# Buffer placement for the kept expert rows at the tail of the routed-expert phase

A Trainium2 kernel in Tile, reviewed for correctness before it was run.

## The reference

~~~python
import math
import jax, jax.numpy as jnp
from jax import lax
import numpy as np
D_MODEL = 1024
BATCH = 1
SEQ = 512
DEPTH = 1
MEM_LEN = 256
CHUNK = 128
A_GROUPS = 8
A_WIDTH = D_MODEL
A_GROUP_DIM = A_WIDTH // A_GROUPS
SB_HEADS = 8
SB_HEAD_DIM = D_MODEL // SB_HEADS
SB_WIDTH = SB_HEADS * SB_HEAD_DIM
Q_BLOCK = 128
MEM_HEADS = 4
MEM_HEAD_DIM = 128
MEM_WIDTH = MEM_HEADS * MEM_HEAD_DIM
N_EXPERTS = 64
TOP_K = 8
N_GROUPS = 8
TOPK_GROUPS = 4
EXPERT_HIDDEN = 256
SHARED_HIDDEN = 256
ROUTED_SCALE = 2.5
MOE_BLOCK = 256
LN_EPS = 1e-5
ALPHA = (2 * DEPTH) ** 0.25
BETA = (8 * DEPTH) ** -0.25
IN_WIDTH = 2 * A_WIDTH + 3 * SB_WIDTH + 2 * D_MODEL
kernel_name = "hybrid_gmlp_stickbreak_mem_moe_deepnorm"
def layer_norm(x, g, b):
    xf = x.astype(jnp.float32)
    mu = jnp.mean(xf, axis=-1, keepdims=True)
    var = jnp.mean(jnp.square(xf - mu), axis=-1, keepdims=True)
    y = (xf - mu) * lax.rsqrt(var + LN_EPS) * g.astype(jnp.float32) + b.astype(jnp.float32)
    return y.astype(x.dtype)
def chunk_gmlp(u, v, ln_g, ln_b, w_s, b_s):
    bsz, seq, _ = u.shape
    n_chunks = seq // CHUNK
    v = layer_norm(v, ln_g, ln_b).reshape(bsz, n_chunks, CHUNK, A_GROUPS, A_GROUP_DIM)
    w = jnp.tril(w_s)
    mixed = jnp.einsum('gts,bcsgd->bctgd', w, v) + b_s.T[None, None, :, :, None]
    return u * mixed.reshape(bsz, seq, A_WIDTH)
def stick_breaking_attention(q, k, v):
    seq = q.shape[1]
    scale = SB_HEAD_DIM ** -0.5
    outs = []
    for i in range(seq // Q_BLOCK):
        q0 = i * Q_BLOCK
        kend = q0 + Q_BLOCK
        qb = q[:, q0:kend]
        kb = k[:, :kend]
        vb = v[:, :kend]
        z = jnp.einsum('bqhd,bkhd->bhqk', qb, kb,
                       preferred_element_type=jnp.float32) * scale
        t_pos = q0 + jnp.arange(Q_BLOCK)
        s_pos = jnp.arange(kend)
        mask = s_pos[None, :] < t_pos[:, None]
        log_stay = jnp.where(mask, jax.nn.log_sigmoid(-z), 0.0)
        log_w = jax.nn.log_sigmoid(z) + lax.cumsum(log_stay, axis=3, reverse=True) - log_stay
        a = jnp.where(mask, jnp.exp(log_w), 0.0)
        outs.append(jnp.einsum('bhqk,bkhd->bqhd', a.astype(v.dtype), vb))
    return jnp.concatenate(outs, axis=1)
def memory_attention(x, mem, w_q, w_kv, w_o):
    bsz, seq, _ = x.shape
    q = (x @ w_q).reshape(bsz, seq, MEM_HEADS, MEM_HEAD_DIM)
    k, v = jnp.split(mem @ w_kv, 2, axis=-1)
    k = k.reshape(bsz, MEM_LEN, MEM_HEADS, MEM_HEAD_DIM)
    v = v.reshape(bsz, MEM_LEN, MEM_HEADS, MEM_HEAD_DIM)
    logits = jnp.einsum('bqhd,bmhd->bhqm', q, k,
                        preferred_element_type=jnp.float32) * (MEM_HEAD_DIM ** -0.5)
    p = jax.nn.softmax(logits, axis=-1).astype(v.dtype)
    o = jnp.einsum('bhqm,bmhd->bqhd', p, v).reshape(bsz, seq, MEM_WIDTH)
    return o @ w_o
def swiglu(x, w_gate, w_up, w_down):
    return (jax.nn.silu(x @ w_gate) * (x @ w_up)) @ w_down
def route(xf, w_router, e_bias):
    n_tok = xf.shape[0]
    scores = jax.nn.sigmoid(xf.astype(jnp.float32) @ w_router.astype(jnp.float32))
    sel = scores + e_bias.astype(jnp.float32)[None, :]
    grouped = sel.reshape(n_tok, N_GROUPS, N_EXPERTS // N_GROUPS)
    group_score = jnp.sum(lax.top_k(grouped, 2)[0], axis=-1)
    _, gidx = lax.top_k(group_score, TOPK_GROUPS)
    gmask = jnp.any(gidx[:, :, None] == jnp.arange(N_GROUPS)[None, None, :], axis=1)
    emask = jnp.repeat(gmask, N_EXPERTS // N_GROUPS, axis=1)
    sel = jnp.where(emask, sel, -jnp.inf)
    _, idx = lax.top_k(sel, TOP_K)
    w = jnp.take_along_axis(scores, idx, axis=1)
    w = w / jnp.sum(w, axis=-1, keepdims=True) * ROUTED_SCALE
    return idx, w
def routed_experts(xf, idx, gate_w, w_gate, w_up, w_down):
    n_tok, d = xf.shape
    n_assign = n_tok * TOP_K
    flat_e = idx.reshape(-1).astype(jnp.int32)
    flat_tok = jnp.repeat(jnp.arange(n_tok, dtype=jnp.int32), TOP_K)
    flat_w = gate_w.reshape(-1)
    order = jnp.argsort(flat_e)
    e_sorted = flat_e[order]
    tok_sorted = flat_tok[order]
    w_sorted = flat_w[order]
    counts = jnp.bincount(flat_e, length=N_EXPERTS).astype(jnp.int32)
    start = jnp.cumsum(counts) - counts
    padded = (counts + MOE_BLOCK - 1) // MOE_BLOCK * MOE_BLOCK
    pad_end = jnp.cumsum(padded)
    pad_start = pad_end - padded
    dest = pad_start[e_sorted] + (jnp.arange(n_assign, dtype=jnp.int32) - start[e_sorted])
    n_blocks = -(-n_assign // MOE_BLOCK) + N_EXPERTS
    n_rows = n_blocks * MOE_BLOCK
    row_tok = jnp.full((n_rows,), n_tok, jnp.int32).at[dest].set(tok_sorted)
    row_w = jnp.zeros((n_rows,), xf.dtype).at[dest].set(w_sorted.astype(xf.dtype))
    block_start = jnp.arange(n_blocks, dtype=jnp.int32) * MOE_BLOCK
    block_e = jnp.minimum(jnp.searchsorted(pad_end, block_start, side='right'),
                          N_EXPERTS - 1).astype(jnp.int32)
    x_pad = jnp.concatenate([xf, jnp.zeros((1, d), xf.dtype)], axis=0)
    def block_fn(args):
        toks, e = args
        xb = x_pad[toks]
        return swiglu(xb, w_gate[e], w_up[e], w_down[e])
    yb = lax.map(block_fn, (row_tok.reshape(n_blocks, MOE_BLOCK), block_e))
    y = yb.reshape(n_rows, d) * row_w[:, None]
    return jax.ops.segment_sum(y, row_tok, num_segments=n_tok + 1)[:n_tok]
def setup_inputs(seed: int = 0) -> dict:
    key = jax.random.key(seed)
    ks = jax.random.split(key, 32)
    f32 = jnp.float32
    def nrm(k, shape, scale):
        return jax.random.normal(k, shape, f32) * scale
    return {
        "x": nrm(ks[0], (BATCH, SEQ, D_MODEL), 1.0),
        "mem": nrm(ks[1], (BATCH, MEM_LEN, D_MODEL), 1.0),
        "ln_in_g": 1.0 + nrm(ks[2], (D_MODEL,), 0.02),
        "ln_in_b": nrm(ks[3], (D_MODEL,), 0.02),
        "w_in": nrm(ks[4], (DEPTH, D_MODEL, IN_WIDTH), D_MODEL ** -0.5),
        "b_in": nrm(ks[5], (DEPTH, IN_WIDTH), 0.02),
        "ln_v_g": 1.0 + nrm(ks[6], (DEPTH, A_WIDTH), 0.02),
        "ln_v_b": nrm(ks[7], (DEPTH, A_WIDTH), 0.02),
        "w_spatial": nrm(ks[8], (DEPTH, A_GROUPS, CHUNK, CHUNK), CHUNK ** -0.5),
        "b_spatial": 1.0 + nrm(ks[9], (DEPTH, A_GROUPS, CHUNK), 0.02),
        "w_out": nrm(ks[10], (DEPTH, D_MODEL, D_MODEL), BETA * D_MODEL ** -0.5),
        "ln1_g": 1.0 + nrm(ks[11], (DEPTH, D_MODEL), 0.02),
        "ln1_b": nrm(ks[12], (DEPTH, D_MODEL), 0.02),
        "w_mem_q": nrm(ks[13], (DEPTH, D_MODEL, MEM_WIDTH), D_MODEL ** -0.5),
        "w_mem_kv": nrm(ks[14], (DEPTH, D_MODEL, 2 * MEM_WIDTH), D_MODEL ** -0.5),
        "w_mem_o": nrm(ks[15], (DEPTH, MEM_WIDTH, D_MODEL), BETA * MEM_WIDTH ** -0.5),
        "ln2_g": 1.0 + nrm(ks[16], (DEPTH, D_MODEL), 0.02),
        "ln2_b": nrm(ks[17], (DEPTH, D_MODEL), 0.02),
        "w_router": nrm(ks[18], (DEPTH, D_MODEL, N_EXPERTS), D_MODEL ** -0.5),
        "router_bias": nrm(ks[19], (DEPTH, N_EXPERTS), 0.01),
        "w_exp_gate": nrm(ks[20], (DEPTH, N_EXPERTS, D_MODEL, EXPERT_HIDDEN), D_MODEL ** -0.5),
        "w_exp_up": nrm(ks[21], (DEPTH, N_EXPERTS, D_MODEL, EXPERT_HIDDEN), D_MODEL ** -0.5),
        "w_exp_down": nrm(ks[22], (DEPTH, N_EXPERTS, EXPERT_HIDDEN, D_MODEL), BETA * EXPERT_HIDDEN ** -0.5),
        "w_sh_gate": nrm(ks[23], (DEPTH, D_MODEL, SHARED_HIDDEN), D_MODEL ** -0.5),
        "w_sh_up": nrm(ks[24], (DEPTH, D_MODEL, SHARED_HIDDEN), D_MODEL ** -0.5),
        "w_sh_down": nrm(ks[25], (DEPTH, SHARED_HIDDEN, D_MODEL), BETA * SHARED_HIDDEN ** -0.5),
        "ln3_g": 1.0 + nrm(ks[26], (DEPTH, D_MODEL), 0.02),
        "ln3_b": nrm(ks[27], (DEPTH, D_MODEL), 0.02),
    }
def reference(x, mem, ln_in_g, ln_in_b, w_in, b_in, ln_v_g, ln_v_b, w_spatial, b_spatial,
              w_out, ln1_g, ln1_b, w_mem_q, w_mem_kv, w_mem_o, ln2_g, ln2_b,
              w_router, router_bias, w_exp_gate, w_exp_up, w_exp_down,
              w_sh_gate, w_sh_up, w_sh_down, ln3_g, ln3_b):
    bsz, seq, d = x.shape
    split_at = [A_WIDTH, 2 * A_WIDTH,
                2 * A_WIDTH + SB_WIDTH,
                2 * A_WIDTH + 2 * SB_WIDTH,
                2 * A_WIDTH + 3 * SB_WIDTH,
                2 * A_WIDTH + 3 * SB_WIDTH + D_MODEL]
    x = layer_norm(x, ln_in_g, ln_in_b)
    for l in range(DEPTH):
        proj = x @ w_in[l] + b_in[l]
        u_a, v_a, q_b, k_b, v_b, g_a, g_b = jnp.split(proj, split_at, axis=-1)
        y_a = chunk_gmlp(jax.nn.gelu(u_a, approximate=False), jax.nn.gelu(v_a, approximate=False),
                         ln_v_g[l], ln_v_b[l], w_spatial[l], b_spatial[l])
        heads = (bsz, seq, SB_HEADS, SB_HEAD_DIM)
        y_b = stick_breaking_attention(q_b.reshape(heads), k_b.reshape(heads),
                                       v_b.reshape(heads)).reshape(bsz, seq, SB_WIDTH)
        merged = jax.nn.sigmoid(g_a) * y_a + jax.nn.sigmoid(g_b) * y_b
        x = layer_norm(ALPHA * x + merged @ w_out[l], ln1_g[l], ln1_b[l])
        m = memory_attention(x, mem, w_mem_q[l], w_mem_kv[l], w_mem_o[l])
        x = layer_norm(ALPHA * x + m, ln2_g[l], ln2_b[l])
        xf = x.reshape(bsz * seq, d)
        idx, gate_w = route(xf, w_router[l], router_bias[l])
        moe = swiglu(xf, w_sh_gate[l], w_sh_up[l], w_sh_down[l]) + \
            routed_experts(xf, idx, gate_w, w_exp_gate[l], w_exp_up[l], w_exp_down[l])
        x = layer_norm(ALPHA * x + moe.reshape(bsz, seq, d), ln3_g[l], ln3_b[l])
    return x
_drawn_inputs = setup_inputs
def setup_inputs(seed=0):
    import zlib
    import numpy as np
    out = dict(_drawn_inputs(seed))
    spreads = {}
    factors = {'ln_v_g': 3.783, 'ln_v_b': 4.184, 'b_spatial': 4.178, 'ln3_g': 2.801, 'ln3_b': 3.118}
    for name, (base, spread) in spreads.items():
        noise = np.random.default_rng([zlib.crc32(name.encode()), seed]).standard_normal(out[name].shape)
        drawn = base * np.exp(spread * noise) if base else spread * noise
        out[name] = __import__('jax').numpy.asarray(drawn.astype(out[name].dtype))
    for name, factor in factors.items():
        out[name] = (out[name] * factor).astype(out[name].dtype)
    return out
~~~

## The kernel before

This version deadlocked:

~~~text
DeadlockException: Deadlock detected!
Tile wraw_12522 (needed by I-12368, BassTileLoopBlock from kernel.py::884) is waiting for a slot of tag 'w2' of pool 'wr' (bufs=1); all of that tag's slots are held by wraw_12207.
If the tiles on a line above must be live at the same time, raise bufs= for their tag or give some of them another tag.
  line 956, in kernel: with tile.TileContext(nc) as tc:
~~~

Parts that the change does not touch are left out, as marked.

~~~python
from contextlib import ExitStack
from itertools import chain
import concourse.bass as bass
import concourse.tile as tile
from concourse import mybir
from concourse.masks import make_identity
from concourse._compat import with_exitstack
FT = mybir.dt.float32
FR = mybir.dt.float32r
BF = mybir.dt.bfloat16
I32 = mybir.dt.int32
AF = mybir.ActivationFunctionType
OP = mybir.AluOpType
PSUM = bass.MemoryType.PSUM
DRAM = bass.MemoryType.DRAM
T = 512
D = 1024
KC = 8
NCH = 4
H = 8
MH = 4
ML = 256
NE = 64
EH = 256
ALPHA = 2.0 ** 0.25
EPS = 1e-5
SCALE = 128.0 ** -0.5
NEG = -1e30
RA, RP, RX = 3, 7, 10
XT = ("x01", "x23", "t01")
@with_exitstack
def decoder_layer(ctx: ExitStack, tc: tile.TileContext, I, out, dbg=None):
    nc = tc.nc
    dbg = dbg or {}
    cp = ctx.enter_context(tc.tile_pool(name="cp", bufs=1, reuse_waits="tile"))
    wq = ctx.enter_context(tc.tile_pool(name="wq", bufs=4, reuse_waits="tile"))
    pp = ctx.enter_context(tc.tile_pool(name="pp", bufs=1, space=PSUM))
    dp = ctx.enter_context(tc.tile_pool(name="dp", bufs=1, space=DRAM))
    sm = ctx.enter_context(tc.tile_pool(name="sm", bufs=4, reuse_waits="tile"))
    wr = ctx.enter_context(tc.tile_pool(name="wr", bufs=1, reuse_waits="tile"))
    ring = Ring(wr, 4)
    xx = ctx.enter_context(tc.tile_pool(name="xx", bufs=1, reuse_waits="tile"))
    xl = ctx.enter_context(tc.tile_pool(name="xl", bufs=1, reuse_waits="tile"))
    xp_ctx = ctx.enter_context(ExitStack())
    xp = xp_ctx.enter_context(tc.tile_pool(name="xp", bufs=1, reuse_waits="tile"))
    x2d = dp.tile([T, D], FT, name="x2d")
    accs = [dp.tile([T, D], FT, name="acc%d" % i) for i in range(2)]
    x2dv = x2d.rearrange("(c t) d -> t c d", t=128)
    accv = [a.rearrange("(c t) d -> t c d", t=128) for a in accs]
    def row_pair(name, tag):
        t = xx.tile([128, 2, D], FT, name=name, tag=tag)
        return [t[:, i] for i in range(2)]
    def accps(i=None):
        return pp.tile([128, 512], FT, name="acc", tag="a", bufs=4)
    def trps():
        return pp.tile([128, 512], FT, name="trp", tag="b", bufs=2)
    def zps():
        return pp.tile([128, 512], FT, name="zp", tag="c", bufs=2)
    idf = cp.tile([128, 128], FT, name="idf")
    make_identity(nc, idf)
    mhalf = cp.tile([128, 80], FT, name="mhalf")[:, 0:1]
    nc.vector.memset(mhalf, -0.5)
    def bcast(src, n):
        return bass.AP(tensor=src.tensor, offset=src.offset, ap=[[0, 128], [1, n]])
    def split(hi, lo, src):
        return nc.scalar.copy(hi, src), nc.vector.tensor_sub(lo, src, hi.bitcast(FT))
    def mm3(ps, s, m, start, stop):
        nc.tensor.matmul(ps, s[0], m[0], start=start, stop=False)
        nc.tensor.matmul(ps, s[0], m[1], start=False, stop=False)
        nc.tensor.matmul(ps, s[1], m[0], start=False, stop=stop)
    def wpieces(view, K, N):
# ... lines 72 to 74 left out
        for k0 in range(0, K, per):
            raw.append(ring.tile([128, per, N]))
            nc.sync.dma_start(raw[-1], view[:, k0:k0 + per])
        for k0, r in zip(range(0, K, per), raw):
            for k1 in range(0, per, kk):
                hi = wq.tile([128, kk, N], FR, name="whi", tag="h")
                lo = wq.tile([128, kk, N], FR, name="wlo", tag="l")
                split(hi, lo, r[:, k1:k1 + kk])
                for j in range(kk):
                    yield k0 + k1 + j, (hi[:, j], lo[:, j])
    def resident(view, K, N):
        return [w for _, w in wpieces(view, K, N)]
# ... lines 87 to 91 left out
    def centred(dst, src, g):
        st = sm.tile([128, 2, 6], FT, name="st", tag="st")
        for j in range(2):
            nc.vector.bn_stats(st[:, j], src[:, j * 512:(j + 1) * 512])
        mv = sm.tile([128, 2], FT, name="mv", tag="mv")
        nc.vector.bn_aggr(mv, st)
        rs = sm.tile([128, 1], FT, name="rs", tag="rs")
# ... lines 99 to 105 left out
    xTh = xp.tile([128, KC, T], FR, name="xTh", tag="xTh")
    xTl = xl.tile([128, KC, T], FR, name="xTl", tag="xTl")
    X = row_pair("X01", "x01") + row_pair("X23", "x23")
# ... lines 109 to 112 left out
    def norm_in(c, gb, junk):
        nm = sm.tile([128, 1], FT, name="nm", tag="nm")
# ... lines 115 to 117 left out
    def residual_norm(c, sums, gb, junk):
        nm = sm.tile([128, 1], FT, name="nm", tag="nm")
        nc.vector.tensor_scalar(nm, sums[:, c, 0:1], sums[:, c, 1:2], -1.0 / D, op0=OP.add, op1=OP.mult)
        return norm_tail(c, nm, gb, junk)
    def norm_tail(c, nm, gb, junk):
        sq = sm.tile([128, 1], FT, name="sq", tag="sq")
# ... lines 124 to 132 left out
    def xm(k):
        return xTh[:, k], xTl[:, k]
    def transpose_split(hi, lo, src, c):
        sv = src.rearrange("t (p k) -> t k p", k=KC)
        for k0 in range(0, KC, 4):
# ... lines 138 to 140 left out
            sl = (slice(None), slice(k0, k0 + 4), slice(c * 128, (c + 1) * 128))
            last = split(hi[sl], lo[sl], ps)
        return last
    Kf = xx.tile([128, MH, ML], FT, name="Kf", tag="t2")
    Vf = xx.tile([128, 2, 512], FT, name="Vf", tag="t3")
    xv = I["x"][0].rearrange("(c t) d -> t c d", t=128)
    with tc.tile_pool(name="pk", bufs=1, reuse_waits="tile") as pk:
        mth = pk.tile([128, KC, ML], FR, name="mth")
        mtl = pk.tile([128, KC, ML], FR, name="mtl")
        mts = []
        w_kv = I["w_mem_kv"][0].rearrange("(p k) n -> p k n", k=KC)
        for c in range(2):
            mt = pk.tile([128, D], FT, name="mt", tag="mt", bufs=2)
# ... lines 154 to 163 left out
        junk = pk.tile([128, D], FT, name="junk")
        brow = pk.tile([56, 128], FT, name="brow")
# ... lines 166 to 176 left out
        bcol = cp.tile([128, 56], FT, name="bcol")
# ... lines 178 to 205 left out
    nmask = cp.tile([128, 128], FT, name="nmask")
# ... lines 207 to 209 left out
    ones = cp.tile([128, 1], FT, name="ones")
    nc.vector.memset(ones, 1.0)
    yp_ctx = ctx.enter_context(ExitStack())
    yq = yp_ctx.enter_context(tc.tile_pool(name="yq", bufs=1, reuse_waits="tile"))
    Y = [yq.tile([128, T], FT, name="Y%d" % h, tag="y%d" % h) for h in range(H)]
    with tc.tile_pool(name="pb", bufs=1, reuse_waits="tile") as pb:
        ATh = pb.tile([128, NCH, T], FR, name="ATh")
        ATl = pb.tile([128, NCH, T], FR, name="ATl")
        nc.vector.memset(ATh[:, 3, 256:384].bitcast(FT), 0.0)
        nc.vector.memset(ATl[:, 3, 256:384].bitcast(FT), 0.0)
        def fm_split(tag, base, dst):
            def evac(j, ps):
                hi = pb.tile([128, T], FR, name=tag + "h", tag=tag + "h", bufs=2)
                lo = pb.tile([128, T], FR, name=tag + "l", tag=tag + "l", bufs=2)
                b = bcol[:, base + j:base + j + 1]
                nc.scalar.activation(hi, ps, AF.Identity, bias=b)
                nc.vector.scalar_tensor_tensor(lo, ps, b, hi.bitcast(FT), op0=OP.add, op1=OP.subtract)
                dst.append((hi, lo))
            return evac
        def attend(h, q, k, v):
            for i in range(NCH):
# ... lines 231 to 236 left out
                be = pb.tile([128, T], FT, name="be", tag="be", bufs=2)
                sy = pb.tile([128, T + 1], FT, name="sy", tag="sy", bufs=1)
                qq = pb.tile([128, T], FT, name="qq", tag="qq", bufs=1)
# ... lines 240 to 255 left out
        for hp in range(H // 2):
# ... lines 257 to 260 left out
            vh = pb.tile([128, NCH, 256], FR, name="vh", tag="vh")
            vl = pb.tile([128, NCH, 256], FR, name="vl", tag="vl")
            bvb = pb.tile([128, 256], FT, name="bvb", tag="bvb", bufs=2)
# ... lines 264 to 276 left out
    up = up_ctx.enter_context(tc.tile_pool(name="up", bufs=1, reuse_waits="tile"))
    U = [up.tile([128, T], FT, name="U%d" % h, tag="u%d" % h) for h in range(H)]
    with tc.tile_pool(name="pa", bufs=1, reuse_waits="tile") as pa:
        V = pa.tile([128, NCH, D], FT, name="V")
        bva = pa.tile([128, D], FT, name="bva")
        nc.scalar.dma_start(bva, bcast(I["b_in"][0, D:2 * D], D))
        bsp = pa.tile([128, H, 128], FT, name="bsp")
        nc.scalar.dma_start(bsp.rearrange("p g t -> p (g t)"), bcast(I["b_spatial"][0], D))
        wsp = pa.tile([128, H, 128], FT, name="wsp")
# ... lines 286 to 300 left out
        wT = pa.tile([128, H, 128], FT, name="wT")
# ... lines 302 to 313 left out
        for g in range(H):
# ... lines 315 to 318 left out
            tm = pa.tile([128, NCH, 128], FT, name="tm", tag="tm", bufs=2)
# ... lines 320 to 322 left out
    w2x = ctx.enter_context(tc.tile_pool(name="w2x", bufs=1, side="right", reuse_waits="tile"))
    kv_ctx = ctx.enter_context(ExitStack())
    kvp = kv_ctx.enter_context(tc.tile_pool(name="kvp", bufs=1, side="right", reuse_waits="tile"))
    KTh = kvp.tile([128, MH, ML], FR, name="KTh")
    KTl = kvp.tile([128, MH, ML], FR, name="KTl")
    Vl = kvp.tile([128, 2, 512], FR, name="Vl")
    with tc.tile_pool(name="pm", bufs=1, reuse_waits="tile") as pm:
        gb1 = ln_load(I["ln1_g"], I["ln1_b"])
        M = []
        def ga_block(n0):
            def evac(j, ps):
                h = n0 // 128 + j
                sg = pm.tile([128, T], FT, name="sg", tag="sg", bufs=2)
# ... lines 336 to 338 left out
                M.append((up.tile([128, T], FR, name="Mh%d" % h, tag="u%d" % h),
                          yq.tile([128, T], FR, name="Ml%d" % h, tag="y%d" % h)))
# ... lines 341 to 347 left out
        Vh = xx.tile([128, 2, 512], FR, name="Vh", tag="t2")
        split(Vh, Vl, Vf)
        w_out = I["w_out"][0].rearrange("(k p) n -> p k n", p=128)
        sums = pm.tile([128, NCH, 2], FT, name="sums")
        junk = pm.tile([128, D], BF, name="junk")
# ... lines 353 to 370 left out
    if "x1" in dbg:
        [nc.sync.dma_start(dbg["x1"][c * 128:(c + 1) * 128], X[c]) for c in range(NCH)]
    ring.add(w2x, 2)
    rp_ctx = ctx.enter_context(ExitStack())
    rt = rp_ctx.enter_context(tc.tile_pool(name="rt", bufs=1, reuse_waits="tile"))
    iota1 = cp.tile([128, 128], FT, name="iota1")
# ... lines 377 to 380 left out
    posm = cp.tile([128, NCH, NE], FT, name="posm")
    PL = 5
    pay = cp.tile([128, NCH, NE, PL], BF, name="pay")
    cnt = cp.tile([128, NE], FT, name="cnt")
    wroh = rt.tile([128, KC, NE], FR, name="wroh")
    wrol = rt.tile([128, KC, NE], FR, name="wrol")
    rb = rt.tile([128, NE], FT, name="rb")
    nc.scalar.dma_start(rb, bcast(I["router_bias"], NE))
    before = rt.tile([128, 128], BF, name="before")
# ... lines 390 to 392 left out
    onesb = rt.tile([128, 128], BF, name="onesb")
# ... lines 394 to 398 left out
    Mb = rt.tile([128, NCH, NE], BF, name="Mb")
    W = rt.tile([128, NCH, NE], FT, name="W")
    G12 = rt.tile([128, NCH, 12], FT, name="G12")
    nc.vector.memset(G12, NEG)
    g8 = rt.tile([128, NCH, 8], FT, name="g8")
    def scores(c0):
# ... lines 405 to 408 left out
        lTs = rt.tile([NE, 256], FT, name="lTs")
# ... lines 410 to 413 left out
        sc = rt.tile([128, 2, NE], FT, name="sc")
        nc.scalar.activation(sc, lg, AF.Sigmoid)
        return sc
    def choose(c0, sc):
        cc = slice(c0, c0 + 2)
        se = rt.tile([128, 2, NE], FT, name="se")
        nc.vector.tensor_tensor(se, sc, rb[:, None, :].to_broadcast([128, 2, NE]), op=OP.add)
        m8 = rt.tile([128, 2, 8, 8], FT, name="m8")
# ... lines 422 to 428 left out
        gr = rt.tile([128, 2, 12], FT, name="gr")
        for i in range(2):
            nc.vector.match_replace(gr[:, i], g8[:, c0 + i], G12[:, c0 + i], -NEG)
        gk = rt.tile([128, 2, 8], FT, name="gk")
# ... lines 433 to 436 left out
        t8 = rt.tile([128, 2, 8], FT, name="t8")
        su = rt.tile([128, 2], FT, name="su2")
# ... lines 439 to 452 left out
    with tc.tile_pool(name="pc", bufs=1, reuse_waits="tile") as pc:
        gb2 = ln_load(I["ln2_g"], I["ln2_b"])
        wro = pc.tile([128, KC, NE], FT, name="wro")
        nc.scalar.dma_start(wro, I["w_router"][0].rearrange("(p k) n -> p k n", k=KC))
        split(wroh, wrol, wro)
        sums = pc.tile([128, NCH, 2], FT, name="sums")
        junk = pc.tile([128, D], BF, name="junk")
        QTh = pc.tile([128, MH, T], FR, name="QTh")
        QTl = pc.tile([128, MH, T], FR, name="QTl")
# ... lines 462 to 472 left out
        def softmax(hf, h):
            exs = []
            for c in range(2):
# ... lines 476 to 478 left out
                mx = sm.tile([128, 1], FT, name="mx", tag="mx")
                nc.vector.tensor_reduce(out=mx, in_=zp[:, 0:ML], op=OP.min, axis=mybir.AxisListType.X)
                ex = pc.tile([128, ML], FT, name="ex", tag="ex", bufs=3)
                su = sm.tile([128, 1], FT, name="su", tag="su")
                nc.scalar.activation(ex, zp[:, 0:ML], AF.Exp, scale=-1.0, bias=mx, accum_out=su)
                nc.vector.reciprocal(su, su)
                nc.vector.tensor_scalar(ex, ex, su, None, op0=OP.mult)
                exs.append(ex)
            return exs
        def weights_T(exs):
            PTh = pc.tile([128, 2, 256], FR, name="PTh", tag="PTh", bufs=2)
            PTl = pc.tile([128, 2, 256], FR, name="PTl", tag="PTl", bufs=2)
            ps = trps().rearrange("p (j t) -> p j t", j=2)
            for c in range(2):
                for j in range(2):
                    nc.tensor.transpose(ps[:, j, c * 128:(c + 1) * 128], exs[c][:, j * 128:(j + 1) * 128], idf)
            split(PTh, PTl, ps)
            return PTh, PTl
        def values(hf, h, P):
            hs = slice(hf * 256, (hf + 1) * 256)
            op = accps()[:, 0:256]
            ds_ = slice(h * 128, (h + 1) * 128)
            for j in range(2):
                mm3(op, (Vh[:, j, ds_], Vl[:, j, ds_]), (P[0][:, j], P[1][:, j]), j == 0, j == 1)
            split(QTh[:, h, hs], QTl[:, h, hs], op)
        def mem_o(c, n0):
            cs = slice(c * 128, (c + 1) * 128)
            ps = accps()
            for k in range(MH):
                w = (wo[k][0][:, n0:n0 + 512], wo[k][1][:, n0:n0 + 512])
                mm3(ps, (QTh[:, k, cs], QTl[:, k, cs]), w, k == 0, k == MH - 1)
            residual(c, n0, ps, sums)
        def norm(c):
            last = residual_norm(c, sums, gb2, junk)
            nc.scalar.dma_start(x2dv[:, c], X[c])
            return last
        def finish(c):
            last = transpose_split(xTh, xTl, X[c], c)
            ax = pc.tile([128, D], FT, name="ax", tag="ax", bufs=1)
            nc.scalar.activation(ax, X[c], AF.Copy, scale=ALPHA)
            nc.scalar.dma_start(accv[0][:, c], ax)
            return last
        for j in range(MH - 1):
            mem_q(0, j)
        fill = [lambda j=j: mem_q(1, j) for j in range(MH)]
        wo = []
        def load_wo():
            wo.extend(resident(I["w_mem_o"][0].rearrange("(k p) n -> p k n", p=128), MH, D))
        fill2 = [lambda: mem_o(0, 0), lambda: (mem_o(0, 512), norm(0)),
                 lambda: mem_o(1, 0), lambda: (mem_o(1, 512), norm(1))]
        fill += fill2
        heads = [(hf, h) for hf in range(2) for h in range(MH)]
        z = softmax(*heads[0])
        mem_q(0, MH - 1)
        for i, (hf, h) in enumerate(heads):
            P = weights_T(z)
            if i + 1 < len(heads):
                z = softmax(*heads[i + 1])
            fill[i]()
            values(hf, h, P)
            if i == MH - 1:
                load_wo()
        finish(0)
        mem_o(2, 0)
        mem_o(2, 512)
        norm(2)
        finish(1)
        mem_o(3, 0)
        mem_o(3, 512)
        norm(3)
        finish(2)
        sc = scores(0)
        last = finish(3)
        with tc.issue_after(last[1].ins):
            choose(0, sc)
        choose(2, scores(2))
    if "x2" in dbg:
        [nc.sync.dma_start(dbg["x2"][c * 128:(c + 1) * 128], X[c]) for c in range(NCH)]
    if "W" in dbg:
        nc.sync.dma_start(dbg["W"].rearrange("(c t) e -> t c e", t=128), W)
    pps = zps()
    for c in range(NCH):
        o = pps[:, c * NE:(c + 1) * NE]
        nc.tensor.matmul(o, before, Mb[:, c], start=True, stop=c == 0)
        for cc in range(c):
            nc.tensor.matmul(o, onesb, Mb[:, cc], start=False, stop=cc == c - 1)
    nc.vector.scalar_tensor_tensor(posm, pps[:, 0:NCH * NE].rearrange("p (c e) -> p c e", c=NCH), 1.0, Mb,
                                   op0=OP.add, op1=OP.mult)
    cps = zps()
    for c in range(NCH):
        nc.tensor.matmul(cps[:, 0:NE], onesb, Mb[:, c], start=c == 0, stop=c == NCH - 1)
    nc.vector.tensor_copy(cnt, cps[:, 0:NE])
    def shared(between):
        with tc.tile_pool(name="sh", bufs=1, reuse_waits="tile") as sh:
            HTh = sh.tile([128, 2, T], FR, name="HTh")
            HTl = sh.tile([128, 2, T], FR, name="HTl")
            wsg = resident(I["w_sh_gate"][0].rearrange("(p k) n -> p k n", k=KC), KC, EH)
            wsu = resident(I["w_sh_up"][0].rearrange("(p k) n -> p k n", k=KC), KC, EH)
            for hf in range(2):
                hs = slice(hf * 256, (hf + 1) * 256)
                for j in range(2):
                    js = slice(j * 128, (j + 1) * 128)
                    pg, pu = accps()[:, 0:256], accps()[:, 0:256]
                    for w, ps in ((wsg, pg), (wsu, pu)):
                        for k in range(KC):
                            mm3(ps, (w[k][0][:, js], w[k][1][:, js]), (xTh[:, k, hs], xTl[:, k, hs]),
                                k == 0, k == KC - 1)
                    SG = sh.tile([128, 256], FT, name="SG", tag="SG", bufs=2)
                    nc.scalar.activation(SG, pg, AF.Silu)
                    nc.vector.tensor_tensor(SG, SG, pu, op=OP.mult)
                    split(HTh[:, j, hs], HTl[:, j, hs], SG)
            between()
            stage = xp.tile([128, NCH, D], FT, name="stage", tag="xTh")
            wsd = ring.tile([128, 2, D])
            nc.sync.dma_start(wsd, I["w_sh_down"][0].rearrange("(k p) n -> p k n", p=128))
            for n0 in (0, 512):
                hi = wq.tile([128, 2, 512], FR, name="shi", tag="h")
                lo = wq.tile([128, 2, 512], FR, name="slo", tag="l")
                split(hi, lo, wsd[:, :, n0:n0 + 512])
                for c in range(NCH):
                    cs = slice(c * 128, (c + 1) * 128)
                    ps = accps()
                    for k in range(2):
                        mm3(ps, (HTh[:, k, cs], HTl[:, k, cs]), (hi[:, k], lo[:, k]), k == 0, k == 1)
                    nc.scalar.copy(stage[:, c, n0:n0 + 512], ps)
                    if n0:
                        nc.scalar.dma_start(accv[1][:, c], stage[:, c])
    kv_ctx.close()
    w2a = ctx.enter_context(tc.tile_pool(name="w2a", bufs=1, side="right", reuse_waits="tile"))
    ea = ctx.enter_context(tc.tile_pool(name="ea", bufs=2, side="right", reuse_waits="tile"))
    late = []
    mark = [None]
    xgs = []
    for i in range(4):
        t = ea.tile([128, D], FT, name="xg%d" % i, tag="xg%d" % i, bufs=1)
        nc.gpsimd.memset(t, 0.0)
        xgs.append(t)
    def gather(idx):
        xg = xgs.pop(0)
        nc.gpsimd.indirect_dma_start(out=xg, out_offset=None, in_=x2d,
                                     in_offset=bass.IndirectOffsetOnAxis(ap=idx, axis=0),
                                     bounds_check=T - 1, oob_is_err=False)
        return xg
    def load_gu(gate_v, up_v):
        halves = []
        for k0 in (0, 4):
            t = ring.tile([128, 2, 4, EH])
            for j, v in enumerate((gate_v, up_v)):
                nc.sync.dma_start(t[:, j], v[:, k0:k0 + 4])
            halves.append(t)
        return halves
    def load_d(down_v):
        t = ring.tile([128, 2, D])
        nc.sync.dma_start(t, down_v)
        return t
    def block_x(xg, slot):
        xb = late[1][:, slot]
        transpose_split(xb[:, :, 0], xb[:, :, 1], xg, 0)
        xgs.append(xg)
    def block_up(wgu, slot, half, hp):
        x = late[1][:, slot]
        for k0 in range(4 * half, 4 * half + 4, 2):
            hi = wq.tile([128, 2, 2, EH], FR, name="ehi", tag="h")
            lo = wq.tile([128, 2, 2, EH], FR, name="elo", tag="l")
            split(hi, lo, wgu[half][:, :, k0 - 4 * half:k0 - 4 * half + 2].rearrange("p g k n -> p k g n"))
            for j in range(2):
                k = k0 + j
                m = (hi[:, j].rearrange("p g n -> p (g n)"), lo[:, j].rearrange("p g n -> p (g n)"))
                mm3(hp, (x[:, k, 0], x[:, k, 1]), m, k == 0, k == KC - 1)
    def block_h(hp, gate):
        hh = late[0].tile([128, EH], FT, name="hh", tag="hh")
        nc.scalar.activation(hh, hp[:, 0:EH], AF.Silu)
        mark[0] = nc.vector.scalar_tensor_tensor(hh, hp[:, EH:2 * EH], gate, hh, op0=OP.mult, op1=OP.mult)
        hv = hh.rearrange("t (p k) -> t k p", k=2)
        hps = zps().rearrange("p (k t) -> p k t", k=4)
        for k in range(2):
            nc.tensor.transpose(hps[:, k], hv[:, k], idf)
        hth = late[0].tile([128, 2, 128], FR, name="hth", tag="hth")
        htl = late[0].tile([128, 2, 128], FR, name="htl", tag="htl")
        split(hth, htl, hps[:, 0:2])
        return hth, htl
    def down_split(wd):
        w = []
        for k in range(2):
            hi = wq.tile([128, D], FR, name="dhi", tag="h")
            lo = wq.tile([128, D], FR, name="dlo", tag="l")
            split(hi, lo, wd[:, k])
            w.append((hi, lo))
        return w
    def down(w, h):
        yps = [accps(), accps()]
        for k in range(2):
            for j in range(2):
                js = slice(j * 512, (j + 1) * 512)
                mm3(yps[j], (h[0][:, k], h[1][:, k]), (w[k][0][:, js], w[k][1][:, js]), k == 0, k == 1)
        return yps
    def block_keep(yps, idx):
        tok = sm.tile([128, 1], FT, name="tok", tag="nm")
        nc.vector.tensor_copy(tok, idx)
        if not ohs:
            o = ring.tile([128, 4, T], FR)
            ohs.extend(o[:, i] for i in range(4))
        oh = ohs.pop(0)
        y = ring.tile([128, 2, D], FR)
        hi, lo = y[:, 0], y[:, 1]
        nc.vector.tensor_scalar(oh, iotaT, tok, None, op0=OP.is_equal)
        for j in range(2):
            js = slice(j * 512, (j + 1) * 512)
            split(hi[:, js], lo[:, js], yps[j])
        return oh, hi, lo
    def kept_rows(kept, c, n0):
        return close_rows(kept, c, n0, accps(), True)
    def open_rows(kept, c, n0, more):
        ps = accps()
        nc.tensor.matmul(ps, idf, more[c][:, n0:n0 + 512], start=True, stop=False)
        return close_rows(kept, c, n0, ps, False, False)
    def close_rows(kept, c, n0, ps, start=False, stop=True):
        last = 2 * len(kept) - 1
        i = 0
        for oh, hi, lo in kept:
            for y in (hi, lo):
                nc.tensor.matmul(ps, oh[:, c * 128:(c + 1) * 128], y[:, n0:n0 + 512],
                                 start=start and i == 0, stop=stop and i == last)
                i += 1
        return ps
    def block_down(w, h, idx, acc):
        yps = down(w, h)
        ys = late[0].tile([128, D], FT, name="ys", tag="ys")
        nc.scalar.copy(ys[:, 0:512], yps[0])
        nc.scalar.copy(ys[:, 512:1024], yps[1])
        nc.gpsimd.indirect_dma_start(out=accs[acc], out_offset=bass.IndirectOffsetOnAxis(ap=idx, axis=0),
                                     in_=ys, in_offset=None, bounds_check=T - 1, oob_is_err=False,
                                     compute_op=OP.add)
    EB = 8
    idxs = ea.tile([128, NE + 1], I32, name="idxs", bufs=1)
    gates = ea.tile([128, NE + 1], FT, name="gates", bufs=1)
    def finish_lists(lps, e0, n):
        sl = slice(e0, e0 + n)
        gl = ea.tile([128, 2, EB], FT, name="gl", tag="gl")
        nc.vector.tensor_copy(gl[:, :, 0:n], lps[:, :, 0:4:2].rearrange("p e j -> p j e"))
        nc.vector.scalar_tensor_tensor(idxs[:, sl], lps[:, :, 1], 1024.0, gl[:, 0, 0:n], op0=OP.add, op1=OP.add)
        nc.vector.tensor_tensor(gl[:, 1, 0:n], gl[:, 1, 0:n], lps[:, :, 3], op=OP.add)
        mark[0] = nc.vector.tensor_tensor(gates[:, sl], gl[:, 1, 0:n], lps[:, :, 4], op=OP.add)
    def entry(e):
        i = column[e]
        return idxs[:, i:i + 1], gates[:, i:i + 1]
    t3 = xx.tile([128, 2048], BF, name="io2", tag="t3")
    iotab = t3[:, 0:128].rearrange("p (s i) -> p s i", i=2)
    nc.vector.tensor_copy(t3[:, 0:128], iota1)
    posb = t3[:, 128:128 + NE * NCH * 2].rearrange("p (e c i) -> p e c i", c=NCH, i=2)
    for i in range(2):
        nc.vector.tensor_copy(posb[:, :, :, i].rearrange("p e c -> p c e"), posm)
    def lists(es):
        n = len(es)
        lps = zps()[:, 0:n * PL].rearrange("p (e j) -> p e j", e=n)
        for i in range(0, n, 2):
            e = es[i]
            oh = ea.tile([128, 2 * NCH, 64, 2], BF, name="oh", tag="oh")
            nc.vector.tensor_tensor(oh, iotab[:, None].to_broadcast([128, 2 * NCH, 64, 2]),
                                    posb[:, e:e + 2].rearrange("p e c i -> p (e c) i")[:, :, None, :]
                                    .to_broadcast([128, 2 * NCH, 64, 2]), op=OP.is_equal)
            for j in range(2):
                for c in range(NCH):
                    nc.tensor.matmul(lps[:, i + j], oh[:, j * NCH + c].rearrange("p s i -> p (s i)"),
                                     pay[:, c, e + j], start=c == 0, stop=c == NCH - 1)
        finish_lists(lps, column[es[0]], n)
    queue = list(range(NE))
    column = {e: i for i, e in enumerate(queue + [None])}
    plain = list(queue)
    queue.insert(NE - 8, None)
    fetch = list(queue)
    wg_v = I["w_exp_gate"][0].rearrange("e (p k) n -> p e k n", k=KC)
    wu_v = I["w_exp_up"][0].rearrange("e (p k) n -> p e k n", k=KC)
    wd_v = I["w_exp_down"][0].rearrange("e (p k) n -> p e k n", k=2)
    oend = cp.tile([128, NE], FT, name="oend")
    obeg = cp.tile([128, NE], FT, name="obeg")
    jj = cp.tile([128, 1], FT, name="jj")
    novi = cp.tile([1, 1], I32, name="novi")
    def overflow_tables():
        nc.vector.tensor_scalar(obeg, cnt, 128.0, None, op0=OP.is_gt)
        for lim in (256.0, 384.0):
            nc.vector.scalar_tensor_tensor(obeg, cnt, lim, obeg, op0=OP.is_gt, op1=OP.add)
        nc.vector.tensor_tensor_scan(oend, obeg, ones.to_broadcast([128, NE]), 0.0, op0=OP.add, op1=OP.mult)
        nc.vector.tensor_tensor(obeg, oend, obeg, op=OP.subtract)
        nc.vector.memset(jj, 0.0)
        nc.vector.tensor_scalar(novi, oend[0:1, NE - 1:NE], 1.0, None, op0=OP.max)
    def overflow_list(op_):
        t1 = op_.tile([128, NE], FT, name="t1")
        eid = op_.tile([128, 1], FT, name="eid")
        nc.vector.scalar_tensor_tensor(t1, oend, jj, ones.to_broadcast([128, NE]), op0=OP.is_le, op1=OP.mult,
                                       accum_out=eid)
        eii = op_.tile([1, 1], I32, name="eii")
        nc.vector.tensor_scalar(eii, eid[0:1], float(NE - 1), None, op0=OP.min)
        es = bass.ds(nc.vector.value_load(eii[0:1, 0:1], min_val=0, max_val=NE - 1), 1)
        base = op_.tile([128, 1], FT, name="base")
        nc.vector.tensor_scalar(base, obeg[:, es], jj, -128.0, op0=OP.subtract, op1=OP.mult)
        iob = op_.tile([128, 128], FT, name="iob")
        nc.vector.tensor_scalar(iob, iota1, base, 128.0, op0=OP.add, op1=OP.add)
        oh = op_.tile([128, NCH, 128], BF, name="oh2")
        nc.vector.tensor_tensor(oh, iob[:, None, :].to_broadcast([128, NCH, 128]),
                                posm[:, :, es].to_broadcast([128, NCH, 128]), op=OP.is_equal)
        pb20 = op_.tile([128, NCH, PL], BF, name="pb20")
        nc.vector.tensor_copy(pb20, pay[:, :, es].rearrange("p c e j -> p c (e j)"))
        nc.vector.tensor_scalar(jj, jj, 1.0, None, op0=OP.add)
        return eii, oh, pb20
    def overflow_entry(oh, pb20):
        lps = zps()[:, 0:PL].rearrange("p (e j) -> p e j", e=1)
        for c in range(NCH):
            nc.tensor.matmul(lps[:, 0], oh[:, c], pb20[:, c], start=c == 0, stop=c == NCH - 1)
        finish_lists(lps, column[None], 1)
    def views(e):
        return [v[:, e] for v in (wg_v, wu_v, wd_v)]
    def overflow_views(eii):
        er = nc.sync.value_load(eii[0:1, 0:1], min_val=0, max_val=NE - 1)
        return [v[:, bass.ds(er, 1)].rearrange("p e k n -> p (e k) n") for v in (wg_v, wu_v, wd_v)]
    AHEAD = 4
    gx = {}
    lists(plain[0:AHEAD])
    for e in plain[0:AHEAD]:
        gx[e] = gather(entry(e)[0])
    lists(plain[AHEAD:EB])
    overflow_tables()
    def first_rows():
        late.extend([None, xl.tile([128, 2, KC, 2, 128], FR, name="xb", tag="xTl")])
        block_x(gx.pop(queue[0]), 0)
    shared(first_rows)
    ring.add(w2a, 2, RA)
    ring.add(xx, tags=XT, at=RX)
    rp_ctx.close()
    xp_ctx.close()
    w2b_ctx = ctx.enter_context(ExitStack())
    w2b = w2b_ctx.enter_context(tc.tile_pool(name="w2b", bufs=1, reuse_waits="tile"))
    ring.add(w2b, 2, RP)
    ep = w2b_ctx.enter_context(tc.tile_pool(name="ep", bufs=2, reuse_waits="tile"))
    late[0] = ep
    opl = w2b_ctx.enter_context(tc.tile_pool(name="opl", bufs=1, reuse_waits="tile"))
    N = len(queue)
    done = [AHEAD, EB]
    def fetch_next():
        i, n = done
        if i == len(fetch):
            return
        e = fetch[i]
        if i + 1 < len(fetch) and fetch[i + 1] is None:
            with tc.issue_after(mark[0].ins):
                ovx.extend(overflow_list(opl))
        if e is None:
            overflow_entry(*ovx[1:])
        gx[e] = gather(entry(e)[0])
        done[0] += 1
        if n < len(plain) and len([f for f in fetch[i + 1:i + 3] if f in plain[n:]]):
            lists(plain[n:n + EB])
            done[1] += EB
    def block_views(n):
        return overflow_views(ovx[0]) if queue[n] is None else views(queue[n])
    def prepare_x(n):
        block_x(gx.pop(queue[n]), n % 2)
        fetch_next()
    kept, ohs = [], []
    ovx = []
    vs = block_views(0)
    gu = load_gu(*vs[0:2])
    fetch_next()
    prev = None
    for n in range(N):
        if n == N - 6:
            ring.drop(XT)
            iotaT = xx.tile([128, T], FT, name="iotaT", tag="t3")
            nc.gpsimd.iota(iotaT, pattern=[[1, T]], base=0, channel_multiplier=0,
                           allow_small_or_imprecise_dtypes=True)
        idx, gt = entry(queue[n])
        hp = accps()
        block_up(gu, n % 2, 0, hp)
        if prev:
            h = block_h(prev[1], prev[3])
        block_up(gu, n % 2, 1, hp)
        down_v = vs[2]
        if n + 1 < N:
            vs = block_views(n + 1)
            gu = load_gu(*vs[0:2])
        if prev:
            wd = down_split(prev[0])
        if n + 1 < N:
            prepare_x(n + 1)
        if n >= N - 2:
            kept.append(block_keep(down(wd, h), prev[2]))
        elif prev:
            block_down(wd, h, prev[2], n % 2 if n < N - 8 else 1)
        prev = (load_d(down_v), hp, idx, gt)
        if n == N - 1:
            X[:] = row_pair("y01", "x01") + row_pair("y23", "x23")
            for c in range(NCH):
                nc.sync.dma_start(X[c], accv[0][:, c])
            fg, fb = row_pair("fin", "t01")
            junk = xx.tile([128, D], FT, name="junk", tag="t2")
            nc.scalar.dma_start(fg, bcast(I["ln3_g"], D))
            nc.scalar.dma_start(fb, bcast(I["ln3_b"], D))
            X1 = []
            for c0 in (0, 2):
                t = ring.tile([128, 2, D])
                X1 += [t[:, 0], t[:, 1]]
            for c in range(NCH):
                nc.sync.dma_start(X1[c], accv[1][:, c])
    kept.append(block_keep(down(down_split(prev[0]), block_h(prev[1], prev[3])), prev[2]))
    nov = nc.values_load(novi[0:1, 0:1], min_val=1, max_val=32)
    with tc.For_i(1, nov, 1):
# ... lines 885 to 900 left out
    sums = opl.tile([128, NCH, 2], FT, name="fsums")
    halves = [(c, n0) for c in range(NCH) for n0 in (0, 512)]
    begun = []
    def begin():
        if halves:
            c, n0 = halves.pop(0)
            begun.append(open_rows(kept[0:2], c, n0, X1))
    for i in range(3):
        begin()
    def add_kept(c):
        for n0 in (0, 512):
            ps = begun.pop(0)
            residual(c, n0, close_rows(kept[2:], c, n0, ps), sums, 1.0)
            begin()
    def write_out(c, rs):
        w = D // 2 if c == NCH - 1 else D
        for i in range(0, D, w):
            sl = slice(i, i + w)
# ... lines 919 to 926 left out
class Ring:
# ... lines 928 to 935 left out
    def tile(self, shape, dtype=FT):
        pool, tag = self.slots.pop(0)
        self.slots.append((pool, tag))
        return pool.tile(shape, dtype, name="wraw", tag=tag, bufs=1)
_INS = ["x", "mem", "ln_in_g", "ln_in_b", "w_in", "b_in", "ln_v_g", "ln_v_b", "w_spatial", "b_spatial",
# ... lines 941 to 943 left out
def kernel(**inputs):
# ... lines 945 to 949 left out
    for name in _INS:
        a = np.ascontiguousarray(inputs[name])
        arrays["in_%s_dram" % name] = a
        aps[name] = nc.dram_tensor("in_%s_dram" % name, a.shape, mybir.dt.from_np(a.dtype),
                                   kind="ExternalInput").ap()
    out = nc.dram_tensor("out_0_dram", (1, T, D), FT, kind="ExternalOutput").ap()
# ... lines 956 to 960 left out
~~~

## The change

The last three expert blocks are not scattered to DRAM. `block_keep` holds each block's result on chip as a one-hot matrix and a high/low split, and these are summed by matmul after the overflow loop. The change relieves the weight ring: the first kept block puts its halves in two `ys` tiles of pool `ep`, which `block_down` no longer needs by then. Later kept blocks still take one ring tile each, so the overflow loop should find free ring slots for its weights.

~~~diff
--- before.py
+++ after.py
@@ -678,10 +678,13 @@
         if not ohs:
             o = ring.tile([128, 4, T], FR)
             ohs.extend(o[:, i] for i in range(4))
         oh = ohs.pop(0)
-        y = ring.tile([128, 2, D], FR)
-        hi, lo = y[:, 0], y[:, 1]
+        if kept:
+            y = ring.tile([128, 2, D], FR)
+            hi, lo = y[:, 0], y[:, 1]
+        else:
+            hi, lo = [late[0].tile([128, D], FR, name="yk", tag="ys") for _ in range(2)]
         nc.vector.tensor_scalar(oh, iotaT, tok, None, op0=OP.is_equal)
         for j in range(2):
             js = slice(j * 512, (j + 1) * 512)
             split(hi[:, js], lo[:, js], yps[j])
~~~

## The check

The check is the build for the chip, then a run in the instruction-level simulator with its race detector on. The run must end, and the outputs must be finite and agree with the reference within bounds. The ways it can end:

A. it passes
B. a data race: two accesses to the same memory (SBUF, PSUM or DRAM) that nothing orders, a PSUM bank conflict among them
C. a semaphore race: a wait that different increments can meet, or an increment or clear that is not ordered with a wait and can change what the wait sees
D. deadlock or hang: instructions wait on each other for ever, whether the build finds the cycle, the simulator stops, or the run times out
E. NaN or inf turns up in an output or on the way
F. wrong values: finite, but they differ from the reference by more than the check allows
G. a read of memory that was never written or still holds another tile's data, or an access out of bounds
H. the build refuses the kernel: no space, an operand or instruction that the hardware rules do not allow, or a check of the builder such as low-precision accumulation
I. the chip stops the program with an error

## The review, before the run

The main risk is the order of the ring, because the previous build stopped on a ring slot needed by the overflow loop. `Ring.tile` is strictly round-robin: `self.slots.pop(0)` then `append`. A free slot elsewhere in the ring does not help if the next slot in turn is held.

**Ring size at the tail.** The ring has 4 slots in `wr`, 2 in `w2x`, 2 in `w2a`, 3 in `xx` and 2 in `w2b`, which is 13. The first `load_gu` takes 2 tiles and iterations 0 to 58 take 3 each, 179 in all, and 179 mod 13 is 10. The three `XT` slots are then at the head, and `ring.drop(XT)` leaves 10.

**Old order, numbered from the drop.**
- Iterations N-6 to N-3 take 0 to 11.
- At N-2, `load_gu` takes 12 and 13, `o` 14, the first `y` 15 and `load_d` 16.
- At N-1, `y` takes 17, `load_d` 18 and `X1` 19 and 20.
- The last `block_keep` takes 21, and the loop starts at 22.

Modulo 10, the loop's third tile lands on `o` and its fourth on the first `y`.

**Which pair the tool message named.** Slots at positions 3 and 4 come from `w2a`, because `RA` is 3, so `o` (position 4) is not in `wr`. The first `y` (position 5) can be `wr` tag `w2`. The holder's number also lies about as far before the loop block as that `y` would. The waiting tile is numbered 154 after the loop block, which suits a `block_keep` late in the body better than an early weight load. `kept_rows` has no caller in the visible code, and `X` and `X1` are loaded from `accv` before the loop. The hidden body therefore probably ends in `block_keep` plus `kept_rows`, giving four ring tiles per trace: two from `load_gu`, one from `load_d` and one `y`.

**New order.** `kept` is empty only at the first call, so exactly one ring tile disappears. `o` is 14, `load_d` 15, `y` 16, `load_d` 17, `X1` 18 and 19, the last `y` 20. The loop takes 21, 22, 23 and 24. The first three land on spent weights at positions 1, 2 and 3. The fourth lands on position 4, which is `o`.

**Can `o` be released before the loop?** All of `oh` is one tile, read by `open_rows` and `close_rows` for all eight halves after the loop. The halves pass through four `acc` PSUM buffers, and each is freed only after `residual`, which waits on `X`. If the loop updates `X`, it waits for `o`'s slot while `o`'s readers wait for the loop. By count, 5 held plus 4 needed fits in 10, but the rotation does not allow it.

**If the body uses `block_down` instead**, it needs a `ys` tile. Tag `ys` in `ep` has `bufs=2`, and both slots are now `yk` tiles read after the loop. That also cannot proceed. Only a body with three ring tiles and no `ys` escapes.

**Checked and found safe.**
- `yk` is [128, 1024] in FR, the same bytes per partition as `ys`.
- No main-loop `block_down` follows the first `block_keep`, which starts from `n >= N - 2`.
- Earlier `ys` tiles are released once their scatter DMA has read them, so the two `yk` writes can start.
- `split` writes all 1024 columns of `hi` and `lo` before the matmuls, so nothing is read unwritten.
- The one-hot slices number four: three kept and one spare for the loop.
- Values, matmul operand dtypes and PSUM groups are the same as before; only the home of one pair changed.

The least trusted place is the loop's last ring tile against `o`, allocated by `o = ring.tile([128, 4, T], FR)`.

Chances: A 0.10, B 0.01, C 0.01, D 0.83, E 0.005, F 0.015, G 0.01, H 0.015, I 0.005.

Forecast: D.

## The result

The version deadlocked.

~~~text
DeadlockException: Deadlock detected!
Tile wraw_12523 (needed by I-12525, InstTensorCopy from kernel.py::66) is waiting for a slot of tag 'w7' of pool 'w2a' (bufs=1); all of that tag's slots are held by wraw_12206.
If the tiles on a line above must be live at the same time, raise bufs= for their tag or give some of them another tag.
  line 959, in kernel: with tile.TileContext(nc) as tc:
~~~

## The repair

A later version passed the same check. Against the failing version:

~~~diff
--- before.py
+++ after.py
@@ -673,23 +673,25 @@
                 mm3(yps[j], (h[0][:, k], h[1][:, k]), (w[k][0][:, js], w[k][1][:, js]), k == 0, k == 1)
         return yps
     def block_keep(yps, idx):
         tok = sm.tile([128, 1], FT, name="tok", tag="nm")
         nc.vector.tensor_copy(tok, idx)
         if not ohs:
             o = ring.tile([128, 4, T], FR)
             ohs.extend(o[:, i] for i in range(4))
         oh = ohs.pop(0)
-        if kept:
+        if not kept:
+            hi, lo = [late[0].tile([128, D], FR, name="yk", tag="ys") for _ in range(2)]
+        elif len(kept) == 3:
+            hi, lo = [wq.tile([128, D], FR, name="yk", tag=t) for t in "hl"]
+        else:
             y = ring.tile([128, 2, D], FR)
             hi, lo = y[:, 0], y[:, 1]
-        else:
-            hi, lo = [late[0].tile([128, D], FR, name="yk", tag="ys") for _ in range(2)]
         nc.vector.tensor_scalar(oh, iotaT, tok, None, op0=OP.is_equal)
         for j in range(2):
             js = slice(j * 512, (j + 1) * 512)
             split(hi[:, js], lo[:, js], yps[j])
         return oh, hi, lo
     def kept_rows(kept, c, n0):
         return close_rows(kept, c, n0, accps(), True)
     def open_rows(kept, c, n0, more):
         ps = accps()
~~~

## Why

**The lines.** `Ring.tile` hands out slots strictly in turn with `pop(0)` and `append`. The first call of `block_keep` takes `o = ring.tile([128, 4, T], FR)`, and the one-hot rows of all later calls are slices of it. After the change, every later call still takes `y = ring.tile([128, 2, D], FR)`.

**The count.**
- `N` is 65 and the ring has 13 slots at the main loop.
- The first `load_gu` and trips 0 to 58 take 2 + 59·3 = 179 tiles, and 179 mod 13 is 10. If the hidden `Ring.add` inserts at the given index, the three `XT` slots are then at the head. `ring.drop(XT)` leaves ten.
- Counted from the drop, trips N-6 to N-3 take tiles 0 to 11.
- Trip N-2 takes 12 and 13 for gate/up, 14 for `o` and 15 for `load_d`.
- Trip N-1 takes 16 for `y`, 17 for `load_d`, and 18 and 19 for `X1`.
- The third `block_keep` takes 20.
- The overflow body, as inferred for the left-out lines, takes gate/up at 21 and 22, `load_d` at 23 and `y` at 24. Modulo 10, tile 24 falls on position 4, the slot of `o`. Under the same assumption, position 4 is the second slot of `w2a`, which fits the message's tag `w7` of pool `w2a`.

**The message.** `kernel.py::66` is the return line of `split`. Between `wraw_12523` and `I-12525` there is room for one instruction, which fits the `tensor_scalar` on `oh` between `y = ring.tile` and `split`. In the earlier run the holder was 12207. `o` and the first `y` were then allocated one after the other, so 12206 fits `o`. The waiter moved from 12522 to 12523, as expected when two `yk` tiles replace one `y`.

**Who waits for whom.** In code order, `o` comes first, in trip N-2. The waiting `y` comes later, in the fourth `block_keep` call. The visible calls are only three, so the fourth lies in the left-out loop body. After it come `open_rows` and `close_rows`, which read slices of `o` through `oh`. So `y` waits for the release of `o`, and that release waits for matmuls placed after the loop. In addition, the fourth call writes its own one-hot into the last slice of `o`. That row must be live together with the `y` that asks for its slot.

**The change.** It took one pair off the ring. That moved the last request one position earlier, from the slot of the first `y` (tag `w2`) to the slot of `o` (tag `w7`).

**The repair.** The branch `elif len(kept) == 3:` removes the deadlock. It gives the fourth call tiles of pool `wq`, tags `h` and `l`. The body then takes only ring tiles 21, 22 and 23, at positions 1, 2 and 3. Those hold spent weights: the `load_d` of trip N-3 and the gate/up halves taken in trip N-2 and used in trip N-1. This is a cure: by the count, none of the body's ring requests falls on a live tile any more, and the version passed the whole check.

Turning `if kept` into `if not kept` only rearranges branches; the `ys` branch is unchanged. By the count that branch is still needed. Without it the loop would take 22, 23 and 24, and the third would fall on `o` (not run).

**Not settled.** The loop body and `Ring.add` are not printed. By the count, the third tile of the earlier version also fell on `o`, yet that message names only the fourth. Why the first message names the loop block and the second names the copy is not shown either.

## On a chip

The fault does no harm on a chip, because the build stops in `with tile.TileContext(nc) as tc:` and no program comes out. This rests on the tool message.

## The review in hindsight

The review was right in both letter and place. The deciding step was to count ring tiles as a rotation and not as free slots: "The first three land on spent weights at positions 1, 2 and 3. The fourth lands on position 4, which is `o`." The tool then named tag `w7` of pool `w2a`, held by the tile whose number fits `o`. Inferring four ring tiles per body from the tile numbers and the uncalled `kept_rows` supplied what the left-out lines hid, and the `len(kept) == 3` branch bears it out.

One step was weaker than the code allowed. That `o` cannot be released was made conditional: "If the loop updates `X`, it waits for `o`'s slot while `o`'s readers wait for the loop." The stronger ground stood in its safe list as "three kept and one spare for the loop". `oh = ohs.pop(0)` makes the fourth call write into `o` itself, so its `y` could not take that slot whatever the loop does with `X`.

## What to carry to other kernels

When a round-robin allocator runs into long-lived tiles, number every allocation in code order from the last change of the ring and take it modulo the ring size; a sufficient count of free slots does not show that the next slot in turn is free. Removing one allocation shifts every later one by a position, so the collision can move to another live tile. Recount through the last consumer, and check whether a new tile could fall on a buffer that its own block is still using.
